# A change to a kernel

A Trainium2 kernel in raw Bass. Each change is traced through the code before it is run; then its result is given, and at the end why.

## The inputs

From the reference program:

~~~python
D_MODEL = 2048
BATCH = 1
SEQ = 256
DEPTH = 2
GRID_W = 64
CTX_LEN = 256
N_EVEN = (DEPTH + 1) // 2
N_ODD = DEPTH // 2
POOL_WINDOWS = (2, 4, 8, 16)
N_POOL = 4
POOL_W = D_MODEL // 2
POOL_GROUP = POOL_W // N_POOL
RWKV_W = D_MODEL // 2
RWKV_HEAD = 64
RWKV_HEADS = RWKV_W // RWKV_HEAD
LORA_W = 64
GN_EPS = 64e-5
ATT_HEADS = 16
HEAD_DIM = D_MODEL // ATT_HEADS
KV_HEADS = 4
GROUP = ATT_HEADS // KV_HEADS
ATT_W = ATT_HEADS * HEAD_DIM
KV_W = KV_HEADS * HEAD_DIM
AXIS_DIM = HEAD_DIM // 2
ROPE_THETA = 10000.0
Q_BLOCK = 128
EV_GATE_W = POOL_W + RWKV_W
EV_IN = POOL_W + 3 * RWKV_W + 4 * LORA_W + EV_GATE_W
EV_SPLITS = (POOL_W, POOL_W + RWKV_W, POOL_W + 2 * RWKV_W, POOL_W + 3 * RWKV_W,
             POOL_W + 3 * RWKV_W + 2 * LORA_W, POOL_W + 3 * RWKV_W + 4 * LORA_W)
OD_IN = ATT_W + 2 * KV_W + ATT_W
DEEPNORM_ALPHA = (2 * DEPTH) ** 0.25
DEEPNORM_BETA = (8 * DEPTH) ** -0.25
DEPTH_2 = 1
N_MEM = 256
D_MIX = D_MODEL
GROUP_W = D_MIX // 4
GLA_HEADS = 4
def setup_inputs(seed=0):
    out = dict(first_inputs(seed))
    for name, value in second_inputs(seed + 1).items():
        if name != "x":
            out[name + "_2"] = value
    return out
def setup_inputs(seed=0):
    import zlib
    import numpy as np
    out = dict(_drawn_inputs(seed))
    spreads = {}
    factors = {'c_ctx': 2.729,
     'mod_b': 8.0,
     'pool_scale': 8.0,
     'rw_mu_lora': 4.712,
     'rw_w2': 8.0,
     'rw_a0': 8.0,
     'rw_k_k': 8.0,
     'rw_k_a': 7.379,
     'rw_gn_g': 8.0,
     'rw_gn_b': 8.0,
     'q_norm_g': 8.0,
     'k_norm_g': 8.0,
     'gla_gk_b_2': 5.535,
     'gla_norm_g_2': 8.0,
     'hy_ffn_b1_2': 8.0,
     'hy_ffn_b2_2': 7.44,
     'hy_sin_freq_2': 8.0,
     'grp_norm_g_2': 4.238,
     'mem_norm_g_2': 8.0,
     'final_norm_g_2': 2.741}
    for name, (base, spread) in spreads.items():
        noise = np.random.default_rng([zlib.crc32(name.encode()), seed]).standard_normal(out[name].shape)
        drawn = base * np.exp(spread * noise) if base else spread * noise
        out[name] = __import__('jax').numpy.asarray(drawn.astype(out[name].dtype))
    for name, factor in factors.items():
        out[name] = (out[name] * factor).astype(out[name].dtype)
    return out
~~~

## The kernel

This version passes the check below. Parts that the changes do not touch are left out, as marked.

~~~python
from contextlib import ExitStack
import numpy as np
import concourse.bass as bass
from concourse import mybir
F32 = mybir.dt.float32
F32R = mybir.dt.float32r
ALU = mybir.AluOpType
ACT = mybir.ActivationFunctionType
AXX = mybir.AxisListType.X
P = 128
D = 2048
KT = D // P
T = 256
SEQ2 = 2 * T
HPS = 8
NBANK = 8
RING = 3
# ... lines 18 to 20 left out
PIECE = 2048
# ... lines 22 to 28 left out
EV_R, EV_K, EV_V, EV_WD, EV_AD, EV_G = 1024, 2048, 3072, 4096, 4224, 4352
POOL_WINDOWS = (2, 4, 8, 16)
OD_K, OD_V, OD_G = 2048, 2560, 3072
W2_K, W2_V, W2_G, W2_LR, W2_F, W2_H, W2_S = 256, 512, 1024, 1536, 1568, 2080, 3616
def _pack(parts):
    at, cols, off = {}, [], 0
# ... lines 35 to 38 left out
        at[name] = (off, a.shape[1])
# ... lines 40 to 62 left out
def constants_pool():
    t = np.arange(T)
    rows = []
    for w in POOL_WINDOWS:
        lo, hi = np.clip(t - w // 2, 0, T), np.clip(t - w // 2 + w, 0, T)
        rows.append(np.tile(1.0 / (hi - lo), (P, 1)))
# ... lines 69 to 102 left out
    tt = pos / np.float32(T)
# ... lines 104 to 126 left out
for _n, _, _w in VECS:
# ... lines 128 to 132 left out
NVEC = _o
# ... lines 134 to 144 left out
class Engine:
    def __init__(self, sem):
        self.sem, self.queue, self.count, self.seen = sem, [], 0, {}
    def wait(self, *tokens):
        for t in tokens:
            if t is None:
                continue
            if isinstance(t, list):
                self.wait(*t)
            elif self.seen.get(t[0].name, 0) < t[1]:
                self.seen[t[0].name] = t[1]
                self.queue.append(lambda e, t=t: e.wait_ge(t[0], t[1]))
    def do(self, make, *waits):
        self.wait(*waits)
        self.count += 1
        self.queue.append(lambda e: make(e).then_inc(self.sem, 1))
        return self.sem, self.count
    def quiet(self, make, *waits):
        self.wait(*waits)
        self.queue.append(make)
    def now(self):
        return (self.sem, self.count) if self.count else None
# ... lines 167 to 171 left out
        self.ap, self.free = ap, []
class Turn:
    def __init__(self, items):
        self.items, self.n = items, 0
    def next(self):
        self.n += 1
        return self.items[(self.n - 1) % len(self.items)]
class Space:
    def __init__(self, ap, base, end):
        self.ap, self.at, self.end = ap, base, end
    def take(self, n):
        a, self.at = self.at, self.at + n
        assert self.at <= self.end, (self.at, self.end)
        return self.ap[:, a:a + n]
# ... lines 186 to 192 stand in the diff
            return ctx.enter_context(nc.semaphore(name))
        def sb(name, n):
            return ctx.enter_context(nc.sbuf_tensor(name, [P, n], F32))
        V, A, G, PE, S = (Engine(sem(f"s_{n}")) for n in ("dve", "act", "pool", "pe", "sp"))
        banks = [Bank(ctx.enter_context(nc.psum_tensor(f"bank{i}", [P, 512], F32))) for i in range(NBANK)]
        n_load = [0]
        def load(dst, src, *waits):
            n_load[0] += 1
# ... lines 201 to 206 stand in the diff
            if op1 is None:
                return E.do(lambda e: e.tensor_scalar(o, a, s1, None, op0), *w)
            return E.do(lambda e: e.tensor_scalar(o, a, s1, s2, op0, op1), *w)
        def stt(o, a, s, b, op0, op1, *w):
            return V.do(lambda e: e.scalar_tensor_tensor(o, a, s, b, op0, op1), *w)
        def act(o, a, f, *w, scale=1.0, bias=0.0, accum=None):
            if accum is not None:
                return A.do(lambda e: e.activation(o, a, f, bias=bias, scale=scale, accum_out=accum), *w)
            return A.do(lambda e: e.activation(o, a, f, bias=bias, scale=scale), *w)
        def cp(E, o, a, *w):
            if E is A:
                return act(o, a, ACT.Copy, *w)
            return E.do(lambda e: e.tensor_copy(o, a), *w)
        def mm(o, l, r, start, stop, *w, last=False):
            f = lambda e: e.matmul(o, l, r, start=start, stop=stop)
            return PE.do(f, *w) if last else PE.quiet(f, *w)
        def tr(o, a, *w, last=False):
            f = lambda e: e.transpose(o, a, ident)
            return PE.do(f, *w) if last else PE.quiet(f, *w)
        MUL, ADD, SUB, POW = ALU.mult, ALU.add, ALU.subtract, ALU.pow
# ... lines 227 to 239 left out
        free_words = 53140 - (cm_np.shape[1] + NVEC + 16 + KT * 32 + 512 + 192 + 128 + RING * PIECE)
        free_words = free_words // 8 * 8
        arena_at = (nc.sbuf_base + 31) // 32 * 32
        arena = sb("arena", free_words)
# ... lines 244 to 249 left out
        def C(name, rows=P):
# ... lines 251 to 256 left out
        def everyone():
            return [e.now() for e in (V, A, G, PE)]
        def all_wait(tokens):
            for e in (V, A, G, PE, ):
                e.wait(tokens)
        t_cm = load(cm[:], I["k_main"])
        t_vec = load(vec[:], I["k_vec"])
        slots = [{"sem": sem(f"s_w{i}"), "n": 0, "free": None} for i in range(RING)]
        slot_turn = Turn(list(range(RING)))
        halves = [{"sem": sem(f"s_h{i}"), "n": 0, "free": None, "at": (RING - 1) * PIECE + i * (PIECE // 2)}
                  for i in range(2)]
        half_turn = Turn(halves)
        def piece(src, n, half=False):
            if half:
                s = half_turn.next()
                dst = ring[:, s["at"]:s["at"] + n]
            else:
                i = slot_turn.next()
                s = slots[i]
                dst = ring[:, i * PIECE:i * PIECE + n]
            s["n"] += 16
            shaped = dst.rearrange("p (k n) -> p k n", k=src.shape[1])
            S.quiet(lambda e: e.dma_start(shaped, src).then_inc(s["sem"], 16), s["free"])
            return shaped, (s["sem"], s["n"]), s
        def w_src(w, k0, nk, c0, n):
            return w.rearrange("(k p) n -> p k n", p=P)[:, k0:k0 + nk, c0:c0 + n]
        def rows_out(act_t, kt, tiles, w, c0, n, turn, evac, act_tok):
            bs = [turn.next() for _ in tiles]
            nk = min(4, PIECE // n)
            k = 0
            while k < kt:
                m = min(nk, kt - k)
                ap, tok, s = piece(w_src(w, k, m, c0, n), m * n)
                for j in range(m):
                    for b, tl in zip(bs, tiles):
                        end = k + j == kt - 1
                        w8 = [tok, act_tok] + (b.free if k + j == 0 else [])
                        t = mm(b.ap[:, 0:n], act_t(k + j, tl), ap[:, j, :], k + j == 0, end, *w8,
                               last=end or (j == m - 1 and tl == tiles[-1]))
                        if end:
                            evac(b, tl, t)
# ... lines 298 to 311 stand in the diff
                        w8 = [tok, act_tok] + (b.free if k + j == 0 else [])
                        t = mm(b.ap[:, 0:ntok], ap[:, j, f * P:(f + 1) * P], act_t(k + j), k + j == 0, end, *w8,
                               last=end or (j == m - 1 and f == nf - 1))
                        if end:
                            evac(b, f, t)
                    if nf == 1:
                        if j == m - 1:
                            s["free"] = PE.now()
                        yield
                s["free"] = PE.now()
                k += m
                yield
        def rsqrt_col(o, a, mul, add, *w):
            t = ts(V, o, a, mul, add, MUL, ADD, *w)
            return tt(G, o, o, nh.to_broadcast(list(o.shape)), POW, t, t_cm)
        smv = smod[:].rearrange("p (k s) -> p k s", s=32)
        t_sz = V.do(lambda e: e.memset(smod[:], 0.0))
        cv = [vec[:, VEC_AT[n][0]:VEC_AT[n][0] + 16] for n in ("c", "c_ctx")]
        for i in range(2):
# ... lines 331 to 340 stand in the diff
                    ap, tok, s = piece(w_src(I["mod_w"][l], k0, nk, g * 512, 512), nk * 512, half)
                    for j in range(nk):
                        c = (k0 + j) % 4
                        t = mm(b.ap[32 * c:32 * c + 32, :], smv[:, k0 + j, :], ap[:, j, :], k0 + j < 4, k0 + j >= KT - 4,
                               tok, t_sc, *(b.free if k0 == 0 else []), last=j == nk - 1)
                    s["free"] = PE.now()
                    yield
                t = cp(A, mrows[:], b.ap[:], t, PE.now())
                b.free = [t]
                yield
                b = turn.next()
                for f in range(4):
                    t1 = mm(b.ap[:, 2 * f:2 * f + 2], mrows[:, f * P:f * P + P], C("pick"), True, True, t, t_cm, b.free,
                            last=f == 3)
# ... lines 355 to 361 stand in the diff
            return modv[:, i:i + 1]
        SHIFT, SCALE, GATE = 0, 1, 2
        CTX, LAT = 1, 0
        def side_of(seg):
            return CTX if seg == 0 else LAT
        turn_all = Turn(banks)
        sp = Space(arena, 0, free_words)
        hT = sp.take(KT * SEQ2).rearrange("p (k t) -> p k t", k=KT)
        mix_r = sp.take(8 * SEQ2).rearrange("p (k t) -> p k t", k=8)
        mark_mix = sp.at
        t_x = load(hT, I["k_xT"])
        w0h = small[:, 0:16]
        a0h = small[:, 16:32]
        omka = small[:, 32:40]
        v0 = lambda n, w: vec[:, VEC_AT[n][0]:VEC_AT[n][0] + w]
# ... lines 377 to 383 stand in the diff
                h = hT[:, ft, seg * T:(seg + 1) * T]
                sd = side_of(seg)
                if E is A:
                    act(h, h, ACT.Identity, t_x, mod_tok[0], scale=modcol(0, SCALE, ft, sd),
                        bias=modcol(0, SHIFT, ft, sd))
                else:
# ... lines 390 to 395 stand in the diff
        lora = [sp.take(256).rearrange("p (j n) -> p j n", j=2) for _ in range(2)]
        lora_sem = [sem(f"s_lora{i}") for i in range(2)]
        lora_tok = [None, None]
        lraw = sp.take(2 * 516)
# ... lines 400 to 402 left out
        def zero(ap, E=G):
            t_z.append(E.do(lambda e: e.memset(ap, 0.0)))
# ... lines 405 to 410 left out
        def to_padded(dst):
            def evac(b, f, t):
                b.free = [act(dst[:, :, 1:257], b.ap[:, 0:512].rearrange("p (s t) -> p s t", s=2), ACT.Copy, t, t_z)]
            return evac
        hk = lambda k: hT[:, k, :]
        drain(feats_out(hk, KT, SEQ2, ev, EV_WD, 1, big_turn, to_padded(wd_p), t_h0))
        drain(feats_out(hk, KT, SEQ2, ev, EV_AD, 1, big_turn, to_padded(ad_p), t_h0))
        t_l = A.now()
        for j, (src, dst) in enumerate(((wd_p, tw), (ad_p, ta))):
# ... lines 420 to 436 left out
        def big(hp):
# ... lines 438 to 442 left out
            for i, c0 in enumerate((EV_R, EV_K, EV_V)):
                dst = rkv[par][i]
                def evac(b, f, t, dst=dst):
                    b.free = [act(dst[:, :, 1:257], b.ap[:, 0:512].rearrange("p (s t) -> p s t", s=2),
                                  ACT.Copy, t, t_z, rkv_free[par])]
# ... lines 448 to 508 left out
        def unit(d, hp, seg):
            s, turn, par = slot[d], unit_turns[d], hp % 2
            for E in (V, A, G, PE):
                E.wait(s.fence)
            src = rkv[par]
# ... lines 514 to 517 left out
            tok = {}
# ... lines 519 to 534 left out
            st = -1 if d else 1
# ... lines 536 to 547 left out
            first = 3 if d else 0
# ... lines 549 to 716 left out
            b = turn.next()
            t_rk = stt(s.t1, s.r, vcol("r_k", hp), s.kp, MUL, MUL, tok["r"], t_kp)
            mm(b.ap[:, 0:256], C("mean_bd"), y, True, True, t, b.free)
            t = mm(b.ap[:, 256:512], C("ones_bd"), s.t1, True, True, t_rk, last=True)
            t_c = tt(V, yc, y, b.ap[:, 0:256], SUB, t)
# ... lines 722 to 725 left out
            b = turn.next()
            t = yield from head_rsqrt(s, b, sq, C("mean_bd"), GN_EPS, t)
            t = tt(V, yc, yc, b.ap[:, 0:256], MUL, t, t_c)
            b.free = [t]
            t = ts(V, yc, yc, vcol("gn_g", w_i), vcol("gn_b", w_i), MUL, ADD, t, t_vec)
            o_tok[d].append(tt(V, o_d[d][:, cols], yc, s.t1, ADD, t, t_b, o_free))
            s.fence = everyone()
            yield WT[11]
        o_tok = [[], []]
# ... lines 735 to 741 stand in the diff
                while combined[0] < hp - 2:
                    yield 0
                for _ in big(hp):
                    yield 1
                made[0] = hp
        def lane(d):
            for hp in range(HPS):
                while made[0] < hp:
                    next(ahead, None)
                yield from unit(d, hp, 0)
                yield from unit(d, hp, 1)
                if d == 1:
                    combine(hp)
        def combine(hp):
            nonlocal o_free, mixr_tok
            t = tt(V, o_d[0], o_d[0], o_d[1], ADD, o_tok[0], o_tok[1])
            t = stt(mix_r[:, hp, :], o_d[0], 0.5, sg[hp % 2], MUL, MUL, t, sg_tok[hp % 2])
# ... lines 759 to 761 left out
            rkv_free[hp % 2] = everyone()
            combined[0] = hp
        drain(big(0))
# ... lines 765 to 767 left out
        while lanes[0] or lanes[1]:
            for d in range(2):
                if lanes[d] is None or (d == 1 and rounds < LAG):
                    continue
                w = next(lanes[d], None)
                if w is None:
                    lanes[d] = None
                for _ in range(w or 0):
                    n += 1
# ... lines 777 to 783 stand in the diff
        x_tm = sp.take(4 * D).rearrange("p (t n) -> p t n", t=4)
        mark_pool = sp.at
        cpool = sp.take(cp_np.shape[1])
# ... lines 787 to 844 stand in the diff
                  "free": None} for i in range(3)]
        part_turn = Turn(parts)
        class Pair:
            def __init__(self, x, hi, k):
                self.x = x.rearrange("p (k t) -> p k t", k=k)
                t = self.x.shape[2]
                four = lambda ap: [R(ap[:, i * t:(i + 4) * t]).rearrange("p (k t) -> p k t", k=4) for i in range(0, k, 4)]
                lo4, hi4 = four(x), four(hi)
                self.lo = [lo4[i // 4][:, i % 4, :] for i in range(k)]
                self.hi = [hi4[i // 4][:, i % 4, :] for i in range(k)]
                self.tok = [None] * k
            def split(self, k, *w):
                t = cp(A, self.hi[k], self.x[:, k, :], *w)
                self.tok[k] = tt(V, self.lo[k], self.x[:, k, :], self.hi[k], SUB, t)
            def cols(self, k, tl=None):
                c = slice(0, self.x.shape[2]) if tl is None else slice(tl * P, tl * P + P)
                return self.hi[k][:, c], self.lo[k][:, c], self.tok[k]
        def rows(act_, kt, tiles, w, c0, n, evac, done=None):
            return dict(act=act_, kt=kt, tiles=tiles, w=w, c0=c0, n=n, evac=evac, done=done, feats=False)
        def feats(act_, kt, w, c0, evac, done=None):
            return dict(act=act_, kt=kt, tiles=[0, 1, 2, 3], w=w, c0=c0, n=512, evac=evac, done=done, feats=True)
        def stream(groups, turn):
            units = []
            for g in groups:
                hk = min(g["kt"], PIECE // 2 // g["n"])
# ... lines 870 to 874 left out
            def prepare(u):
# ... lines 876 to 878 left out
                ap, tok, s = cur[0]
                x = part_turn.next()
                v = lambda a: a[:, 0:m * g["n"]].rearrange("p (k n) -> p k n", k=m)
                hi, lo = v(x["hi"]), v(x["lo"])
# ... lines 883 to 885 left out
            def products(u, p):
                g, k0, m2, h, m = u
                hi, lo, tok, x = p
                if k0 + h == 0:
                    g["banks"] = [turn.next() for _ in g["tiles"]]
# ... lines 891 to 893 left out
                    for b, f in zip(g["banks"], g["tiles"]):
# ... lines 895 to 918 left out
        def weave(main, fill, n=1):
# ... lines 920 to 926 left out
        aux = Turn(banks[5:8])
        row = lambda ap: ap.unsqueeze(0).to_broadcast([P, ap.shape[0]])
        def gate_rows(l, side_, dst, turn, tmp, *w):
            for q in range(4):
                b = turn.next()
                for j in range(4):
                    ft = 4 * q + j
                    t = ts(V, tmp[:, j * P:j * P + P], ident, modcol(l, GATE, ft, side_), None, MUL, None,
                           mod_tok[l], t_cm, PE.now(), *w)
                for j in range(4):
                    tm = mm(b.ap[:, j * P:j * P + P], C("ones"), tmp[:, j * P:j * P + P], True, True, t, b.free,
                            last=j == 3)
                b.free = [cp(A, dst[:, q * 512:q * 512 + 512], b.ap[:], tm, *w)]
            return A.now()
        def layer_norm_end(E, xt, g_bc, b_bc, st, *w):
            t = V.do(lambda e: e.bn_aggr(st[:, 24:26], st[:, 0:24]), V.now(), *w)
            t = rsqrt_col(st[:, 26:27], st[:, 25:26], 1.0, RMS_EPS, t)
            t = stt(st[:, 27:28], st[:, 24:25], -1.0, st[:, 26:27], MUL, MUL, t)
            t = act(xt, xt, ACT.Identity, t, scale=st[:, 26:27], bias=st[:, 27:28])
            t = tt(E, xt, xt, g_bc, MUL, t)
            return tt(E, xt, xt, b_bc, ADD, t)
        fence = everyone()
        all_wait(fence)
        sp = Space(arena, mark_pool, XR)
        gbc = [sp.take(D) for _ in range(2)]
        lng, lnb = sp.take(D), sp.take(D)
        dtmp = sp.take(512)
        lnst = sp.take(128)
        t_ln = [load(lng, row(I["ln_g"][0]), fence), load(lnb, row(I["ln_b"][0]), fence)]
        mix_lo = [at(mark_mix + k * SEQ2, SEQ2) if k < 8 else at(KT * SEQ2 + (k - 8) * SEQ2, SEQ2) for k in range(KT)]
        mix_hi = [R(at(k * SEQ2, SEQ2)) for k in range(KT)]
        mix_tok = []
# ... lines 959 to 965 stand in the diff
        def resid(n):
            def evac(b, tl, t):
                xs = x_tm[:, tl, n * 512:n * 512 + 512]
                t1 = tt(V, b.ap[:], b.ap[:], gbc[tl // 2][:, n * 512:n * 512 + 512], MUL, t, t_g)
                t1 = stt(xs, xs, ALPHA, b.ap[:], MUL, ADD, t1, t_xtm)
# ... lines 971 to 980 stand in the diff
        for ft in range(KT):
            b = turn_all.next()
            for tl in range(4):
                t = tr(b.ap[:, tl * P:tl * P + P], x_tm[:, tl, ft * P:ft * P + P], t_x1, b.free, last=tl == 3)
            t1 = act(h1c.x[:, ft, :], b.ap[:, 0:T], ACT.Identity, t, fz, mod_tok[1], scale=modcol(1, SCALE, ft, CTX),
                     bias=modcol(1, SHIFT, ft, CTX))
            t2 = ts(V, h1l.x[:, ft, :], b.ap[:, T:2 * T], modcol(1, SCALE, ft, LAT), modcol(1, SHIFT, ft, LAT), MUL, ADD,
                    t, t1, fz, mod_tok[1])
            b.free = [t2]
            h1c.split(ft, t1)
            h1l.split(ft, t2)
        fence = everyone()
        xk = x_tm[:, 2:4, :]
        XK = 20480
        sp = Space(arena, XK + 2 * D, XR)
# ... lines 996 to 1000 left out
        rtmp = [sp.take(512) for _ in range(3)]
        crope = sp.take(cr_np.shape[1])
# ... lines 1003 to 1008 left out
        gF = Pair(at(8192, 4096), qsb_, KT)
# ... lines 1010 to 1015 left out
        def to_rows(dst, *w):
            def evac(b, tl, t):
                b.free = [cp((A, V)[tl % 2], dst(tl), b.ap[:], t, *w)]
            return evac
        def head_norm(buf, gain, rope, st, tok):
# ... lines 1021 to 1033 left out
            half = lambda ap: ap[:, 0:256].rearrange("p (h x n) -> p h x n", x=2, n=32)
            for x in range(2):
                x1, x2 = sp5(buf, 0)[:, :, x], sp5(buf, 1)[:, :, x]
# ... lines 1037 to 1077 left out
        def attend(n):
# ... lines 1079 to 1088 left out
            for h in range(4 * n, 4 * n + 4):
                toks = []
                for qt in range(2):
# ... lines 1092 to 1094 left out
                    V.wait(pS_free[i])
                    A.wait(pS_free[i])
# ... lines 1097 to 1118 left out
                tk[h] = cp(V, gF.x[:, h, :], b.ap[:, 0:T], t, tk["h1c"])
                b.free = [tk[h]]
                yield
        def gate_evac(n):
            def evac(b, f, t):
                tmp, h = gtmp[f % 2], 4 * n + f
                t1 = act(tmp, b.ap[:, 0:T], ACT.Tanh, t, gt_free[f % 2], scale=0.5)
                t1 = stt(tmp, tmp, 1.0, b.ap[:, 0:T], ADD, MUL, t1)
                b.free = [t1]
                gt_free[f % 2] = t1 = stt(gF.x[:, h, :], gF.x[:, h, :], 0.5, tmp, MUL, MUL, t1, tk[h])
                gF.split(h, t1, tk["q"])
            return evac
        q_group = lambda n: rows(lambda k, tl: h1l.cols(k, tl), KT, [0, 1], od, n * 512, 512,
                                 to_rows(lambda tl: qsb[:, tl, n * 512:n * 512 + 512]), q_done(n))
        g_group = lambda n: feats(lambda k: h1l.cols(k), KT, od, OD_G + 512 * n, gate_evac(n))
        fill = stream([rows(h1a, KT, [0, 1, 2, 3], od, OD_K, 512, to_rows(lambda tl: ksb[:, tl, :], fence), k_done),
                       rows(h1a, KT, [0, 1, 2, 3], od, OD_V, 512, to_rows(lambda tl: vsb[:, tl, :], fence), v_done),
                       q_group(0), q_group(1), q_group(2), q_group(3)]
                      + [g_group(n) for n in range(4)], st_turn)
        for n in range(4):
            while n not in qn:
# ... lines 1140 to 1145 stand in the diff
        dtmp1 = at(XK + 3 * D, 512)
        lng1, lnb1 = at(0, D), at(D, D)
        lnst1 = at(XK + 3 * D + 512, 64)
        t_ln1 = [load(lng1, row(I["ln_g"][1]), fence), load(lnb1, row(I["ln_b"][1]), fence)]
        t_gb = gate_rows(1, LAT, gb1, aux, dtmp1)
        def resid1(n):
            def evac(b, tl, t):
                xs = xk[:, tl, n * 512:n * 512 + 512]
                t1 = tt(V, b.ap[:], b.ap[:], gb1[:, n * 512:n * 512 + 512], MUL, t, t_gb)
                t1 = stt(xs, xs, ALPHA, b.ap[:], MUL, ADD, t1)
                b.free = [t1]
                V.do(lambda e: e.bn_stats(lnst1[:, 32 * tl + 6 * n:32 * tl + 6 * n + 6], xs), t1)
            return evac
        drain(stream([rows(lambda k, tl: gF.cols(k, tl), KT, [0, 1], I["od_w_out"][0], n * 512, 512, resid1(n))
# ... lines 1160 to 1165 stand in the diff
        MF, RT, GAP, M3 = 8192, 12288, 16384, XK + 2 * D
        rtm_ = at(RT, 4096)
        rtm = rtm_.rearrange("p (t n) -> p t n", t=2)
        def normed(dst, x, g0, turn, *w):
            tn = [[None] * 4 for _ in range(2)]
            for tl in range(2):
                c = st2[:, 4 * tl:4 * tl + 1]
                r = st2[:, 4 * tl + 1:4 * tl + 2]
                t = act(rtm[:, tl, :], x[:, tl, :], ACT.Square, *w, PE.now(), A.now(), accum=c)
                t = rsqrt_col(r, c, 1.0 / D, RMS_EPS, t)
                for q in range(4):
                    o, a = rtm[:, tl, q * 512:q * 512 + 512], x[:, tl, q * 512:q * 512 + 512]
                    if q % 2:
                        tn[tl][q] = ts(V, o, a, r, None, MUL, None, t)
                    else:
                        tn[tl][q] = act(o, a, ACT.Copy, t, scale=r)
                yield
            for ft in range(0, KT, 2):
                b = turn.next()
                for j in range(2):
                    for tl in range(2):
                        t = tr(b.ap[:, (2 * j + tl) * P:(2 * j + tl + 1) * P], rtm[:, tl, (ft + j) * P:(ft + j + 1) * P],
# ... lines 1188 to 1197 left out
        drain(normed(hF, xk, VEC_AT["norm_g"][0], turn_all, t_x2))
        sp = Space(arena, M3, XR)
# ... lines 1200 to 1208 left out
        mF = Pair(mFlat, at(GAP, 4096), KT)
# ... lines 1210 to 1238 left out
        def to_feats(dst, *w):
            def evac(b, f, t):
                b.free = [cp((A, V)[f % 2], dst(f), b.ap[:, 0:T], t, *w)]
# ... lines 1242 to 1256 left out
        drain(stream([rows(hfr, KT, [0, 1], wi, W2_LR, 32, lr_evac, lr_done), feats(hfk, KT, wi, 0, ev_qk)]
# ... lines 1258 to 1263 left out
        def gla():
            t_mix_ = None
            for d in range(2):
                for hp in range(2):
                    fz = everyone()
                    for E in (V, A, G):
                        E.wait(fz)
# ... lines 1271 to 1284 left out
                    st = -1 if d else 1
# ... lines 1286 to 1383 left out
        fill = stream([feats(hfk, KT, wi, W2_S + 512 * n, to_feats(lambda f, n=n: us[:, 4 * n + f, :], t_rt))
# ... lines 1385 to 1387 left out
        drain(fill)
        t_uf = [V.now(), A.now()]
        fence = everyone()
# ... lines 1391 to 1398 left out
        sp.at = hq.at
# ... lines 1400 to 1420 left out
        def ev_h(n):
            def evac(b, f, t):
                t = act(uhp[f][:, 1:257], b.ap[:, 0:T], ACT.Copy, t, t_zu, uh_free[f])
                b.free = [t]
                uh_free[f] = conv3(ucv[:, 4 * n + f, :], uhp[f], "hyw", 4 * n + f, 12, t, t_cv0)
# ... lines 1426 to 1476 left out
        fill = stream([feats(hfk, KT, wi, W2_H + 512 * n, ev_h(n)) for n in range(3)], st_turn)
        weave(local_mixers(), fill, 1.5)
        drain(fill)
        t_cv = V.now()
        fence = everyone()
        all_wait(fence)
        Hr, Hb_ = (at(GAP + 2048 * i, 2048).rearrange("p (f n) -> p f n", f=2) for i in range(2))
        sp.at = keep
# ... lines 1485 to 1545 left out
        for m, dst, side_ in (("hc", Hr, 0), ("hb", Hb_, 1), ("hd", Hd, 0)):
# ... lines 1547 to 1554 left out
        fence = everyone()
        all_wait(fence)
        sp.at = keep
# ... lines 1558 to 1573 left out
        for o in range(2):
# ... lines 1575 to 1584 left out
            for f in range(2):
                oc = slice(o * 512, o * 512 + 512)
                t1 = tt(V, Yr[:, f, :], Zr[:, f, :], Hr[:, f, oc], MUL, t_Z, t_H, PE.now())
                t2 = tt(G, tm1, Zi[:, f, :], Hb_[:, f, oc], MUL, t_Z, t_H, V.now())
                t3 = tt(V, Yr[:, f, :], Yr[:, f, :], tm1, SUB, t1, t2)
                t1 = tt(V, Yi[:, f, :], Zr[:, f, :], Hb_[:, f, oc], MUL, t_Z)
                t2 = tt(G, tm2, Zi[:, f, :], Hd[:, f, oc], MUL, t_Z, V.now())
                t_Y = tt(V, Yi[:, f, :], Yi[:, f, :], tm2, ADD, t1, t2)
            for tl in range(2):
                b = turn_all.next()
                n = 0
                for m, src in (("ic", Yr), ("is", Yi)):
                    for f in range(2):
                        t = mm(b.ap[:], X_(m, f)[:, tl * P:tl * P + P], src[:, f, :], n == 0, n == 3, t_Y, b.free, last=n == 3)
                        n += 1
                t1 = tt(V, tm1, z(tl), skip[:, o * 512:o * 512 + 512], MUL, t_sk, t, V.now())
                t1 = tt(V, tm1, tm1, b.ap[:], ADD, t1)
                b.free = [t1]
                t_z_ = tt(V, z(tl), tm1, gate(tl), MUL, t1)
        tf = []
# ... lines 1605 to 1610 stand in the diff
            mF.split(k, t_mix)
        t_mF = mF.tok[KT - 1]
        def add_to_x(n, got=None):
            def evac(b, tl, t):
                xs = xk[:, tl, n * 512:n * 512 + 512]
                b.free = [tt(V, xs, xs, b.ap[:], ADD, t)]
            return evac
# ... lines 1618 to 1620 left out
        t_mem = load(memr, I["mem_2"][0].rearrange("(t p) n -> p t n", p=P), fence)
        wkv = I["w_xkv_2"][0]
# ... lines 1623 to 1625 left out
        def out_done():
            tx["x3"] = V.now()
            tx["mF"] = PE.now()
        fill = stream([rows(lambda k, tl: mF.cols(k, tl), KT, [0, 1], I["w_out_2"][0], n * 512, 512, add_to_x(n),
                            out_done if n == 3 else None) for n in range(4)], st_turn)
        next(fill)
# ... lines 1632 to 1637 stand in the diff
            return evac
        fill = stream([feats(lambda k: mT.cols(k), KT, wkv, 512 * n, kf_evac(n)) for n in range(4)]
                      + [rows(lambda k, tl: mT.cols(k, tl), KT, [0, 1], wkv, D + 512 * n, 512,
                              to_rows(lambda tl, n=n: vR[:, tl, n * 512:n * 512 + 512], t_mr)) for n in range(4)], st_turn)
        next(fill)
        weave(normed(hF, xk, VEC_AT["norm_g"][0] + 16, aux, tx["x3"]), fill, 1)
        drain(fill)
        t_kv = [A.now(), V.now(), PE.now()]
# ... lines 1646 to 1650 left out
        def cross(h):
            toks = []
            for qt in range(2):
                b = aux.next()
# ... lines 1655 to 1657 left out
                V.wait(t_pf[0])
                A.wait(t_pf[0])
# ... lines 1660 to 1670 left out
            for j in range(4):
# ... lines 1672 to 1676 left out
                ta = cp(A, oF.hi[f], b.ap[:, 0:T], t)
                oF.tok[f] = tt(V, oF.lo[f], b.ap[:, 0:T], oF.hi[f], SUB, ta)
                b.free = [oF.tok[f]]
# ... lines 1680 to 1686 left out
        fill = stream([feats(hfk, KT, I["w_xq_2"][0], 512 * n, to_feats(lambda f, n=n: qF[:, 4 * n + f, :], t_kv),
                             q_ready(n)) for n in range(4)]
                      + [rows(lambda k, tl: oF.cols(k, tl), KT, [0, 1], I["w_xo_2"][0], n * 512, 512, add_to_x(n))
                         for n in range(4)], st_turn)
        for h in range(4):
            while h not in tq:
                next(fill)
            if h < 3:
                weave(cross(h), fill, 1)
            else:
# ... lines 1697 to 1702 stand in the diff
        gts = [at(MF + FT * T + T * i, T) for i in range(2)]
        gt_free = [None, None]
        wgu = I["w_gate_up_2"][0]
        tgate = {}
        def ff_gate(n):
            def evac(b, f, t):
                tmp, c = gts[f % 2], 4 * n + f
                t1 = act(tmp, b.ap[:, 0:T], ACT.Tanh, t, gt_free[f % 2], t_dead, scale=0.5)
                gt_free[f % 2] = tgate[c] = stt(ff.x[:, c, :], tmp, 1.0, b.ap[:, 0:T], ADD, MUL, t1)
                b.free = [tgate[c]]
            return evac
        def ff_up(n):
            def evac(b, f, t):
                c = 4 * n + f
                t1 = stt(ff.x[:, c, :], ff.x[:, c, :], 0.5, b.ap[:, 0:T], MUL, MUL, t, tgate[c])
                b.free = [t1]
                ff.split(c, t1)
            return evac
# ... lines 1721 to 1729 left out
        drain(stream(groups, Turn(banks)))
        t_x5 = V.now()
        t_fg = tx["fg"]
        s_out = sem("s_out")
        for tl in range(2):
# ... lines 1735 to 1740 left out
            S.quiet(lambda e, tl=tl, o=o: e.dma_start(o, xk[:, tl, :]).then_inc(s_out, 16), t)
        S.wait((s_out, 32))
        block = ctx.enter_context(nc.Block())
        @block.sync
        def _(e):
            S.play(e)
        @block.vector
        def _(e):
            V.play(e)
        @block.scalar
        def _(e):
            A.play(e)
        @block.gpsimd
        def _(e):
            G.play(e)
        @block.tensor
        def _(e):
# ... lines 1758 to 1784 left out
~~~

## The check

Each version is built for the chip and then run in the instruction-level simulator with its race detector on. The run must end, and the outputs must be finite and agree with the reference within bounds. A version can fail by a data race, a semaphore race, a deadlock, NaN or inf, wrong values, a read of memory that it has not written, or a refusal by the build. The simulator fills memory that was never written with NaN and refuses most reads of bytes that still belong to an earlier tile. The race detector takes semaphore waits and drains, with what follows from them, as order. Queue order serves between TensorE's matmuls and transposes, except in the row-tile case below; on another engine it does not order a compute instruction's write after an earlier compute instruction's read, whatever the distance. It also counts as data races, when nothing orders them, two engines on one PSUM bank and 32-partition quadrant, reads included; two matmuls from different row tiles of one tiling mode into one bank and quadrant; and two Pool instructions in which different Q7 cores both read or both write the same 16 partitions, the cores being counted from each operand's start partition. A wait on an engine's compute instruction covers its earlier compute instructions. Most reads of SBUF or PSUM bytes last written under another tensor's name are refused, padding included.

## Change 1, to the kernel above

~~~diff
--- before.py
+++ after.py
@@ -186,7 +186,7 @@
 def drain(gen):
     for _ in gen:
         pass
-def program(nc, I, out):
+def program(nc, I, out, marks=None):
     ctx = ExitStack()
     with ctx:
         def sem(name):
@@ -201,6 +201,17 @@
             s = sem(f"s_ld{n_load[0]}")
             S.quiet(lambda e: e.dma_start(dst, src).then_inc(s, 16), *waits)
             return s, 16
+        def mark(name, ap):
+            if marks is not None:
+                shp = list(ap.shape)
+                o = nc.dram_tensor("dbg_" + name, shp, F32, kind="ExternalOutput").ap()
+                sm = sem("s_dbg" + name)
+                t = everyone()
+                S.quiet(lambda e: e.dma_start(o, ap).then_inc(sm, 16), t)
+                S.wait((sm, 16))
+                for e in (V, A, G, PE):
+                    e.wait((sm, 16))
+                marks.append("dbg_" + name)
         def tt(E, o, a, b, op, *w):
             return E.do(lambda e: e.tensor_tensor(o, a, b, op), *w)
         def ts(E, o, a, s1, s2, op0, op1, *w):
@@ -298,14 +309,14 @@
                 s["free"] = PE.now()
                 k += m
                 yield
-        def feats_out(act_t, kt, ntok, w, c0, nf, turn, evac, act_tok):
+        def feats_out(act_t, kt, ntok, w, c0, nf, turn, evac, act_tok, half=False):
             bs = [turn.next() for _ in range(nf)]
             n = nf * P
-            nk = min(kt, PIECE // n)
+            nk = min(kt, PIECE // n // (2 if half else 1))
             k = 0
             while k < kt:
                 m = min(nk, kt - k)
-                ap, tok, s = piece(w_src(w, k, m, c0, n), m * n)
+                ap, tok, s = piece(w_src(w, k, m, c0, n), m * n, half)
                 for j in range(m):
                     for f, b in enumerate(bs):
                         end = k + j == kt - 1
@@ -331,10 +342,10 @@
             t = act(vx[:, 0:16], cv[i], ACT.Tanh, t_vec, V.now(), scale=0.5)
             t = ts(V, vx[:, 0:16], vx[:, 0:16], 0.5, 0.5, MUL, ADD, t)
             t_sc = tt(V, smv[:, :, i], vx[:, 0:16], cv[i], MUL, t, t_sz)
-        def modulation(l, turn, half=False):
+        def modulation(l, turn, first, last, half=False):
             mv = modv[:, 96 * l:96 * l + 96].rearrange("p (f s) -> p f s", s=2)
             mb = vec[:, VEC_AT["mod_b"][0] + 48 * l:VEC_AT["mod_b"][0] + 48 * l + 48]
-            for g in range(12):
+            for g in range(first, last):
                 b = turn.next()
                 nk = 2 if half else 4
                 for k0 in range(0, KT, nk):
@@ -355,7 +366,9 @@
                 t1 = tt(V, mv[:, 4 * g:4 * g + 4, :], b.ap[:, 0:8].rearrange("p (f s) -> p f s", s=2),
                         mb[:, 4 * g:4 * g + 4].unsqueeze(2).to_broadcast([P, 4, 2]), ADD, t1)
                 b.free = [t1]
-            mod_tok[l] = ts(V, mv[:, 16:32, :], mv[:, 16:32, :], 1.0, None, ADD, None, t1)
+                mod_tok[l] = t1
+                if g == 7:
+                    mod_tok[l] = ts(V, mv[:, 16:32, :], mv[:, 16:32, :], 1.0, None, ADD, None, t1)
         mod_tok = [None, None]
         def modcol(l, part, ft, side):
             i = 96 * l + (part * 16 + ft) * 2 + side
@@ -377,7 +390,7 @@
         t_d = ts(V, w0h, v0("w0", 16), 0.5, None, MUL, None, t_vec)
         t_d = ts(V, a0h, v0("a0", 16), 0.5, None, MUL, None, t_vec)
         t_der = ts(V, omka, v0("k_a", 8), -1.0, 1.0, MUL, ADD, t_vec)
-        drain(modulation(0, turn_all))
+        drain(modulation(0, turn_all, 0, 8))
         for ft in range(KT):
             for seg in range(2):
                 E = (V, A)[(ft + seg) % 2]
@@ -390,6 +403,7 @@
                     ts(V, h, h, modcol(0, SCALE, ft, sd), modcol(0, SHIFT, ft, sd), MUL, ADD, t_x, mod_tok[0])
         t_h0 = [V.now(), A.now()]
         ev = I["ev_w_in"]
+        mark('h0', hT)
         big_turn = Turn(banks[0:1])
         side_turn = Turn(banks[1:2])
         unit_turns = [Turn(banks[2:5]), Turn(banks[5:8])]
@@ -735,7 +749,25 @@
         o_free = []
         slots[RING - 1]["free"] and [h.update(free=slots[RING - 1]["free"]) for h in halves]
         slot_turn.items = slot_turn.items[:RING - 1]
-        side = modulation(1, side_turn, half=True)
+        stage = [sp.take(512) for _ in range(2)]
+        stage_tok = [None, None]
+        spill = nc.dram_tensor("spill", [16, P, 512], F32, kind="Internal").ap()
+        spill_tok = []
+        def side_work():
+            yield from modulation(0, side_turn, 8, 12, half=True)
+            yield from modulation(1, side_turn, 0, 12, half=True)
+            for i in range(16):
+                def evac(b, f, t, i=i):
+                    st = stage[i % 2]
+                    t = act(st, b.ap[:, 0:512], ACT.Copy, t, stage_tok[i % 2])
+                    b.free = [t]
+                    s = sem(f"s_sp{i}")
+                    A.quiet(lambda e: e.dma_start(spill[i], st).then_inc(s, 16), t)
+                    stage_tok[i % 2] = (s, 16)
+                    spill_tok.append((s, 16))
+                c0 = P * (i // 2) + (EV_G if i % 2 else 0)
+                yield from feats_out(hk, KT, SEQ2, ev, c0, 1, side_turn, evac, t_h0, half=True)
+        side = side_work()
         made, combined = [0], [-1]
         def bigs():
             for hp in range(1, HPS):
@@ -777,7 +809,10 @@
                     if n % 8 in SIDE or next(ahead, 0) == 0:
                         next(side, None)
             rounds += 1
-        fence = everyone()
+        drain(side)
+        slots[RING - 1]["free"] = PE.now()
+        slot_turn.items = list(range(RING))
+        fence = everyone() + spill_tok
         all_wait(fence)
         sp.at = mark_mix
         mix_p = sp.take(8 * SEQ2).rearrange("p (k t) -> p k t", k=8)
@@ -787,58 +822,56 @@
         poolw = sp.take(2048).rearrange("p (g k n) -> p g k n", g=4, k=2)
         t_cp = load(cpool, I["k_pool"], fence)
         t_pw = load(poolw, I["pool_w"][0].rearrange("g (k p) n -> p g k n", p=P), fence)
-        t_x0 = None
         PADW = 272
-        apad = [sp.take(2 * PADW).rearrange("p (s t) -> p s t", s=2) for _ in range(4)]
-        t_z2 = [G.do(lambda e, a=a: e.memset(a, 0.0)) for a in apad]
-        pooled = [sp.take(512).rearrange("p (s t) -> p s t", s=2) for _ in range(2)]
-        sgp = [sp.take(512) for _ in range(2)]
-        sgq = sp.take(512)
+        pad_ = [sp.take(2 * PADW) for _ in range(8)]
+        apad = [a.rearrange("p (s t) -> p s t", s=2) for a in pad_]
+        sums = [[sp.take(2 * PADW).rearrange("p (s t) -> p s t", s=2) for _ in range(2)] for _ in range(2)]
+        t_zp = [G.do(lambda e, a=a: e.memset(a, 0.0)) for a in pad_ + [x for y in sums for x in y]]
+        assert sp.at <= free_words - 4 * 1024
+        sp.at = free_words - 4 * 1024 - 2048
+        sgp = sp.take(8 * 512).rearrange("p (f t) -> p f t", f=8)
+        pooled = [[sp.take(512).rearrange("p (s t) -> p s t", s=2) for _ in range(2)] for _ in range(2)]
         t_xtm = [load(x_tm[:, 0:2, :], I["ctx"][0].rearrange("(t p) n -> p t n", p=P), fence),
                  load(x_tm[:, 2:4, :], I["x"][0].rearrange("(t p) n -> p t n", p=P), fence)]
-        pool_turn = Turn(banks)
-        t_pl = None
+        t_u = [load(apad[f][:, :, 8:264], spill[2 * f].rearrange("p (s t) -> p s t", s=2), t_zp, spill_tok[2 * f])
+               for f in range(8)]
+        t_sg = [load(sgp[:, f, :], spill[2 * f + 1], fence, spill_tok[2 * f + 1]) for f in range(8)]
         t_mixp = None
+        sgq = [mix_p[:, f, :] for f in range(8)]
         ps_h = small[:, 48:56]
         t_psh = ts(V, ps_h, v0("pool_scale", 8), 0.5, None, MUL, None, t_vec)
+        t_pl, t_si = [None] * 8, [None] * 8
+        pool_free = [None, None]
         for ft in range(8):
             g, w = ft // 2, POOL_WINDOWS[ft // 2]
-            u, sa, sbb = apad[0], apad[1], apad[2]
-            def evac_a(b, f, t):
-                b.free = [act(u[:, :, 8:264], b.ap[:, 0:512].rearrange("p (s t) -> p s t", s=2), ACT.Copy,
-                              t, t_z2, V.now())]
-            drain(feats_out(hk, KT, SEQ2, ev, P * ft, 1, pool_turn, evac_a, t_h0))
-            t = A.now()
-            t = tt(V, sa[:, :, 1:272], u[:, :, 0:271], u[:, :, 1:272], ADD, t, t_z2)
-            src, dst, reach = sa, sbb, 1
-            n = 2
+            E = (V, G)[ft % 2]
+            u, (sa, sbb) = apad[ft], sums[ft % 2]
+            t = tt(E, sa[:, :, 1:272], u[:, :, 0:271], u[:, :, 1:272], ADD, t_u[ft], t_zp, E.now())
+            src, dst, reach, n = sa, sbb, 1, 2
             while n < w:
-                lo, hi = reach, reach
-                t = tt(V, dst[:, :, 8:264], src[:, :, 8 - lo:264 - lo], src[:, :, 8 + hi:264 + hi], ADD, t) if n * 2 == w \
-                    else tt(V, dst[:, :, 4:268], src[:, :, 4 - lo:268 - lo], src[:, :, 4 + hi:268 + hi], ADD, t)
+                at0, to0 = (8, 264) if n * 2 == w else (4, 268)
+                t = tt(E, dst[:, :, at0:to0], src[:, :, at0 - reach:to0 - reach], src[:, :, at0 + reach:to0 + reach], ADD, t)
                 src, dst = dst, src
                 reach *= 2
                 n *= 2
             cnt = cpool[:, cp_at[f"cnt{g}"][0]:cp_at[f"cnt{g}"][0] + T].unsqueeze(1).to_broadcast([P, 2, T])
-            pm = pooled[ft % 2]
-            t = tt(V, pm, src[:, :, 8:264], cnt, MUL, t, t_cp, PE.now())
-            t_pl = tt(V, pm, pm, u[:, :, 8:264], SUB, t)
-            def evac_gp(b, f, t, ft=ft):
-                t1 = act(sgq, b.ap[:, 0:512], ACT.Tanh, t, V.now(), scale=0.5)
-                b.free = [stt(sgp[ft % 2], sgq, 1.0, b.ap[:, 0:512], ADD, MUL, t1)]
-            drain(feats_out(hk, KT, SEQ2, ev, EV_G + P * ft, 1, pool_turn, evac_gp, t_h0))
+            pm = pooled[g % 2][ft % 2]
+            t = tt(E, pm, src[:, :, 8:264], cnt, MUL, t, t_cp, pool_free[g % 2])
+            t_pl[ft] = tt(E, pm, pm, u[:, :, 8:264], SUB, t)
+            t1 = act(sgq[ft], sgp[:, ft, :], ACT.Tanh, t_sg[ft], scale=0.5)
+            t_si[ft] = stt(sgp[:, ft, :], sgq[ft], 1.0, sgp[:, ft, :], ADD, MUL, t1)
             if ft % 2:
                 for i in range(2):
-                    b = pool_turn.next()
+                    b = turn_all.next()
                     for k in range(2):
-                        t = mm(b.ap[:], poolw[:, g, k, i * P:i * P + P], pooled[k].rearrange("p s t -> p (s t)"),
-                               k == 0, k == 1, t_pl, t_pw, b.free, last=k == 1)
-                    t_mixp = stt(mix_p[:, ft - 1 + i, :], b.ap[:], ps_h[:, ft - 1 + i:ft + i], sgp[i], MUL, MUL,
-                                 t, V.now())
+                        t = mm(b.ap[:], poolw[:, g, k, i * P:i * P + P], pooled[g % 2][k].rearrange("p s t -> p (s t)"),
+                               k == 0, k == 1, t_pl[ft - 1], t_pl[ft], t_pw, b.free, last=k == 1)
+                    t_mixp = stt(mix_p[:, ft - 1 + i, :], b.ap[:], ps_h[:, ft - 1 + i:ft + i], sgp[:, ft - 1 + i, :], MUL, MUL,
+                                 t, t_psh, t_si[ft - 1 + i])
                     b.free = [t_mixp]
-        drain(side)
-        slots[RING - 1]["free"] = PE.now()
-        slot_turn.items = list(range(RING))
+                pool_free[g % 2] = t
+        mark('mix_r', mix_r)
+        mark('mix_p', mix_p)
         at = lambda o, n: arena[:, o:o + n]
         XR = free_words - 3 * PIECE
         parts = [{"hi": R(at(XR + i * PIECE, PIECE // 2)), "lo": R(at(XR + i * PIECE + PIECE // 2, PIECE // 2)),
@@ -959,7 +992,6 @@
         for k in range(KT):
             t = cp(A, mix_hi[k], mix_lo[k], t_mixp, mixr_tok)
             mix_tok.append(tt(V, R(mix_lo[k]), mix_lo[k], mix_hi[k], SUB, t))
-        t_g = [gate_rows(0, CTX, gbc[0], aux, dtmp), gate_rows(0, LAT, gbc[1], aux, dtmp)]
         def mix_act(k, tl):
             c = slice(tl * P, tl * P + P)
             return mix_hi[k][:, c], R(mix_lo[k])[:, c], mix_tok[k]
@@ -971,10 +1003,15 @@
                 b.free = [t1]
                 V.do(lambda e: e.bn_stats(lnst[:, 32 * tl + 6 * n:32 * tl + 6 * n + 6], xs), t1)
             return evac
-        drain(stream([rows(mix_act, KT, [0, 1, 2, 3], I["ev_w_out"][0], n * 512, 512, resid(n)) for n in range(4)],
-                     Turn(banks)))
+        fill = stream([rows(mix_act, KT, [0, 1, 2, 3], I["ev_w_out"][0], n * 512, 512, resid(n)) for n in range(4)],
+                      Turn(banks))
+        for _ in range(2):
+            next(fill)
+        t_g = [gate_rows(0, CTX, gbc[0], aux, dtmp), gate_rows(0, LAT, gbc[1], aux, dtmp)]
+        drain(fill)
         t_x1 = [layer_norm_end((G, V)[tl // 2], x_tm[:, tl, :], lng, lnb, lnst[:, 32 * tl:32 * tl + 32], t_ln)
                 for tl in (0, 2, 1, 3)]
+        mark('x1', x_tm)
         fz = PE.now()
         h1l = Pair(at(0, 4096), at(4096, 4096), KT)
         h1c = Pair(at(8192, 4096), at(12288, 4096), KT)
@@ -1140,6 +1177,7 @@
                 next(fill)
             weave(attend(n), fill, 0.5)
         drain(fill)
+        mark('at1', gF.x)
         fence = everyone()
         all_wait(fence)
         gb1 = at(XK + 2 * D, D)
@@ -1160,6 +1198,7 @@
                       for n in range(4)], st_turn))
         t_x2 = [layer_norm_end((V, G)[tl], xk[:, tl, :], lng1, lnb1, lnst1[:, 32 * tl:32 * tl + 32], t_ln1)
                 for tl in range(2)]
+        mark('x2', xk)
         fence = everyone()
         all_wait(fence)
         hF = Pair(at(0, 4096), at(4096, 4096), KT)
@@ -1605,6 +1644,7 @@
         for tl in range(2):
             tf.append(rms_512(urow[:, tl, 0:512], Yr[:, tl, :], 28 + 2 * tl, t_z_, PE.now()))
         t_mix.append(to_mix(lambda tl: Yr[:, tl, :], 8, 1, turn_all, tf))
+        mark('mF', mF.x)
         fence = everyone()
         all_wait(fence)
         for k in range(KT):
@@ -1632,6 +1672,7 @@
         weave(normed(mT, memr, VEC_AT["mem_g"][0], aux, t_mem), fill, 2)
         drain(fill)
         t_mr = [V.now(), A.now()]
+        mark('x3', xk)
         def kf_evac(n):
             def evac(b, f, t):
                 b.free = [cp((A, V)[f % 2], kF[:, 4 * n + f, :], b.ap[:, 0:T], t, tx["mF"])]
@@ -1697,6 +1738,7 @@
                 drain(cross(h))
         drain(fill)
         t_x4 = V.now()
+        mark('x4', xk)
         drain(normed(hF, xk, VEC_AT["norm_g"][0] + 32, turn_all, t_x4))
         t_dead = [PE.now(), V.now(), A.now()]
         ff = Pair(at(MF, FT * T), at(M3, FT * T), FT)
~~~

### Trace

1. Hunks in order.
 - `program` gains `marks`, and `mark` is added, a dump helper.
 - `feats_out` gains `half`.
 - `modulation` gains `first, last`; its `+1` on `mv[:, 16:32, :]` moves to `g == 7`.
 - The first modulation runs groups 0 to 7.
 - `side_work` adds groups 8 to 11, then layer 1, then sixteen projections through bank 1, `stage`, DRAM `spill` and semaphores `s_sp0..15`.
 - `drain(side)` and the return of the third ring slot move before the fence, which gains `spill_tok`.
 - The pool phase loads from `spill`, uses eight `pad_`, four `sums`, four `pooled` and `sgp`, and alternates V and G.
 - `gate_rows` moves after two steps of the output stream.
 - Several `mark` calls are added.

2. `mark`. Everything sits under `if marks is not None`, and the default is None. Arguments are still evaluated: `hT`, `mix_p`, `gF.x`, `xk` and `mF.x` all exist where named. Nothing is emitted.

3. `modulation` split. SHIFT is f 0..15, SCALE 16..31, GATE 32..47, four per group. Groups 0..7 write f 0..31, and at g = 7 SCALE gets its 1, waiting `t1`. `hT` is modulated with that token. Groups 8..11 later write f 32..47, disjoint columns. For layer 1, g = 7 adds 1, then g = 8..11 set `mod_tok[1] = t1`, later V tokens that cover the addition. `gate_rows` runs after `drain(side)`, so `mod_tok[0]` is the token of g = 11. Correct values.

4. Half pieces. With n = 128, `nk = min(16, 2048 // 128 // 2) = 8`, so 8 * 128 = 1024 words, one half slot. Sixteen k make two pieces per projection. At j = 7, `last` is true because f == nf - 1, so `s["free"] = PE.now()` covers all readers. Only the side generator draws on `halves` (semaphores `s_h*`). Their initial `free` is the ring slot's. Could the third slot be refilled too soon? Its `free` becomes `PE.now()` after the drain, past the last half reader, which itself waited for the half's DMA. Closed.

5. Spill, i = 0: PE accumulates in bank 1, A copies to `stage[0]` after `t`, and `b.free = [t]`. The DMA on A's queue waits `t`, A's own count: `seen` is lower, so a real wait is emitted. i = 2: the copy waits `stage_tok[0] = (s_sp0, 16)`, so the DMA's read ends first. i = 15 uses `stage[1]` after `s_sp13`. `i=i`, `st` and `s` are local to each evac call, so the closures hold the proper values. Each semaphore serves one DMA and reaches exactly 16; the Trainium skill's DMA page says only the full 16 means that all data landed. Columns: even i gives `P * (i // 2)`, odd i gives `EV_G + P * (i // 2)`, matching the removed `P * ft` and `EV_G + P * ft`. `hT` stays live, since `big` reads it too.

6. Fence. DMAs on A do not raise `A.count`, so `everyone()` alone would miss the last two. `spill_tok` is added, and `all_wait` and the loads take it. Reusing the stage bytes for `x_tm` or pads is ordered. DRAM reads wait `spill_tok[2 * f]` and `[2 * f + 1]`, appended in order of i.

7. Space. From `mark_mix` = 8192 + 4096 = 12288: `mix_p` to 16384, `x_tm` to 24576, `cpool` (at least four counts of 256) to about 25600, `poolw` to 27648, pads 8 * 544 = 4352 to 32000, sums 2176 to 34176. `sgp` and `pooled` take 4096 + 2048 and end exactly at `free_words`, starting at `free_words - 6144`. The assert allows 2048 words more than is disjoint. Is there an overlap? It needs `free_words` < 40320. The printed formula gives 53140 - 7504 = 45636 less the widths of `cm` and `vec`, so an overlap needs more than 5300 words of constants. Those widths are left out; the names printed are mostly 128-wide matrices and short vectors, which is far less. `stage` adds 1024 words at a total that cannot be formed.

8. Pads and sums. G memsets all twelve buffers. The DMA into `apad[f][:, :, 8:264]` waits `t_zp`; the first add waits `t_u[ft]`, `t_zp` and `E.now()`. ft = 0 (V, w = 2): `sa[t] = u[t-1] + u[t]`, taken directly. ft = 4 (w = 8): `sbb[4:268]` from `sa` at reach 1, then `sa[8:264]` from `sbb[6:262]` and `[10:266]`. ft = 7 (G, w = 16): `sbb[4:268]`, then `sa[4:268]` reading `sbb[2:266]` and `[6:270]`; words 2, 3, 268 and 269 were zeroed and never written since, and their true sums are 0. Finally `sbb[8:264]` reads `sa[4:260]` and `[12:268]`. Each step waits the previous token on its own engine, as Pool needs. V uses `sums[0]`, G uses `sums[1]`; all G operands are SBUF.

9. `pooled[g % 2][ft % 2]`. g = 0 writes set 0, g = 1 set 1, g = 2 waits `pool_free[0]`, the last matmul of g = 0. The matmul waits both `t_pl[ft - 1]` (V) and `t_pl[ft]` (G), plus `t_pw` and `b.free`. No missing producer.

10. Gates. A writes Tanh into `mix_p[:, ft]`; V forms (tanh + 1) * x in `sgp[:, ft]` after `t1`. The final write to `mix_p[:, ft - 1 + i]` waits `t_si`, so the scratch read is finished, and `t_psh`. The 0.5 in `ps_h` remains. Banks come from `turn_all` with each `b.free`, after the fence. Bank 1's last reader, A, is in both.

11. Region reuse: `parts` starts at XR = `free_words - 6144`, exactly over `sgp` and `pooled`. The stream comes after another `everyone()` and `all_wait`. `mix_hi` covers old `hT`; no pool matmul reads `hT` any longer.

12. Moved `gate_rows`. Could an evac run before `t_g` is bound? The group has 16 k and `hk = min(16, 1024 // 512) = 2`, so eight half units; two steps should cover a few k. The yield lines are left out. The first group holds banks 0..3, `aux` holds 5..7, so no bank is shared while open. Group two takes 4..7; its wait lines are left out but banks 5..7 carried `aux` frees already. `resid` runs after binding and waits `t_g`. `dtmp` writes wait `PE.now()`, which names only products already emitted, so no cycle forms.

13. Deadlock: every token names an instruction already emitted, S and A DMAs included, so waits point backward. Sixteen spill and a net dozen or so load semaphores sit inside the 256 on the core, of which some are reserved, on the printed names.

14. Weighing. No printed line leaves an access unordered or a value changed. The riskiest new access is the reuse of `stage` bytes and the reading of `spill`, closed by `fence = everyone() + spill_tok` and the per-load tokens. The residue is arena room for `stage` and the unseen yield pattern of `stream`. The forecast is a pass.

Verdict before the run: it passes the check (chance of passing: 84 in 100).

### Result

The version passed the check.

## Why change 1 passed

A near version failed with a data race:

~~~text
RaceCondition: Single-core race (core 0)
WRITE(arena) without proper synchronization with prior op READ(arena) that updates s_sp14 to 16, but this WRITE only waited on s_sp14 >= 0. The prior op is SDMA packets on HWDGE queue of Activation (qActDynamicHW) engines 0,1,2,3,4,5,6,7,8,9,10,11,12,13,14,15 (#14 on engine 0).
Prior Instruction I-10072 : ACT DMACopy wait:S[s_act]>=828 out=[dt.float32@spill_set+917504:[[512, 128], [1, 512]]] in=[dt.float32@arena_set+42552:[[43624, 128], [1, 512]]] queue=qActDynamicHW mode=Copy oob_is_err=True cce_op=AluOpType.bypass single_packet=False ant_dge_precooked=True  update:S[s_sp14]+=16
[cut]
~~~

From that version to this one:

~~~diff
--- before.py
+++ after.py
@@ -813,5 +813,5 @@
         slots[RING - 1]["free"] = PE.now()
         slot_turn.items = list(range(RING))
-        fence = everyone()
+        fence = everyone() + spill_tok
         all_wait(fence)
         sp.at = mark_mix
@@ -823,5 +823,4 @@
         t_cp = load(cpool, I["k_pool"], fence)
         t_pw = load(poolw, I["pool_w"][0].rearrange("g (k p) n -> p g k n", p=P), fence)
-        t_x0 = None
         PADW = 272
         pad_ = [sp.take(2 * PADW) for _ in range(8)]
~~~

The weakest place is the handover of the `stage` bytes. The last two spills are DMAs issued by `A.quiet`, which raise `s_sp14` and `s_sp15` and not A's count, so `everyone()` says nothing about whether they have finished reading. The line that orders them is `fence = everyone() + spill_tok` with `all_wait(fence)`: V, A, G and PE each wait for 16 on every spill semaphore.

The near version had `fence = everyone()`, and its run names the read by #14 from arena word 42552, with a row pitch of 43624 words. That pitch is `free_words`, so `sgp` starts at 37480 and `pooled` fills 41576 to 43624. `stage[0]`, 42552 to 43064, lies under `pooled[0][1]` (42088 to 42600) and `pooled[1][0]` (42600 to 43112). The write is likely the multiply into one of these; the printed part does not name it. For the one into `pooled[0][1]`, its waits, `t, t_cp, pool_free[g % 2]`, lead back to `t_u[1]`, which covers spill 2, never 14.

The deciding rule, from the check and the message: a compute instruction's write over bytes that a DMA reads must be ordered after that DMA's completion by semaphore waits or drains, with what follows from them, as here by the waits on the spill semaphores. The Trainium skill's DMA page adds that only the full 16 means completion. The near version was not run on a chip, where the overwrite could spoil the spilled data.

The trace in hindsight. The forecast was right. Step 6 decided it: `everyone()` misses the last two DMAs on A, and `spill_tok` supplies the waits. Step 6 is false in "Reusing the stage bytes for `x_tm` or pads": `x_tm` ends at 24576, while `stage` spans 42552 to 43576, under `pooled`. Step 13 is false in "a net dozen or so load": `t_u` and `t_sg` add 16.

Two doubts of step 7 close. With `free_words` at 43624, the pool buffers ending at 34176 leave 3304 words below 37480, taking its estimate of `cpool`, and `stage` ends 48 words inside the arena. Steps 7 and 12 rested on left-out lines, the constant widths and the yields of `stream`; the pass settles both for the simulator.

To carry over. When a change copies SBUF out by DMA and later code reuses the arena, check that the fence names the DMA semaphores themselves, since a fence of engine counts does not cover DMAs those engines issued and have not waited for. Compute which later buffer lies on the staged bytes.
